# A change to a kernel

A Trainium2 kernel in raw Bass. Each change is traced through the code before it is run; then its result is given, and at the end why.

## The inputs

From the reference program:

~~~python
D_MODEL = 1024
BATCH = 1
SEQ = 512
DEPTH = 1
HEAD_DIM = 64
ATTN_WIDTH = D_MODEL // 2
ATTN_HEADS = ATTN_WIDTH // HEAD_DIM
MOBA_BLOCK = 256
MOBA_TOPK = 3
Q_CHUNK = 64
POOL_WIDTH = D_MODEL // 4
POOL_WINDOWS = (2, 4, 8, 16)
POOL_GROUPS = len(POOL_WINDOWS)
POOL_GROUP_DIM = POOL_WIDTH // POOL_GROUPS
CONV_WIDTH = D_MODEL // 4
CONV_KERNEL = 31
N_BRANCHES = 3
D_FF = -(-8 * D_MODEL // (3 * 256)) * 256
REL_BUCKETS = 32
REL_MAX_DIST = 128
EPS = 1e-6
NEG = -1e30
IN_WIDTH = 3 * ATTN_WIDTH + POOL_WIDTH + 2 * CONV_WIDTH + N_BRANCHES * D_MODEL
IN_SPLITS = [ATTN_WIDTH, 2 * ATTN_WIDTH, 3 * ATTN_WIDTH,
             3 * ATTN_WIDTH + POOL_WIDTH,
             3 * ATTN_WIDTH + POOL_WIDTH + 2 * CONV_WIDTH]
kernel_name = "hybrid_gated_moba_pool_conv_block"
_drawn_inputs = setup_inputs
def setup_inputs(seed: int = 0) -> dict:
    key = jax.random.key(seed)
    ks = jax.random.split(key, 20)
    def nrm(k, shape, s):
        return jax.random.normal(k, shape, jnp.float32) * s
    gd = POOL_GROUP_DIM
    return {
        "x": nrm(ks[0], (BATCH, SEQ, D_MODEL), 1.0),
        "pre_mix_g": 1.0 + nrm(ks[1], (DEPTH, D_MODEL), 0.1),
        "w_in": nrm(ks[2], (DEPTH, D_MODEL, IN_WIDTH), D_MODEL ** -0.5),
        "b_gate": nrm(ks[3], (DEPTH, N_BRANCHES * D_MODEL), 0.1),
        "w_attn_o": nrm(ks[4], (DEPTH, ATTN_WIDTH, D_MODEL), ATTN_WIDTH ** -0.5),
        "rel_bias": nrm(ks[5], (REL_BUCKETS, ATTN_HEADS), 0.5),
        "w_pool_g": nrm(ks[6], (DEPTH, POOL_GROUPS, gd, gd), gd ** -0.5),
        "pool_scale": 1.0 + nrm(ks[7], (DEPTH, POOL_WIDTH), 0.1),
        "w_pool_o": nrm(ks[8], (DEPTH, POOL_WIDTH, D_MODEL), POOL_WIDTH ** -0.5),
        "w_dw": nrm(ks[9], (DEPTH, CONV_KERNEL, CONV_WIDTH), CONV_KERNEL ** -0.5),
        "b_dw": nrm(ks[10], (DEPTH, CONV_WIDTH), 0.02),
        "conv_ln_g": 1.0 + nrm(ks[11], (DEPTH, CONV_WIDTH), 0.1),
        "conv_ln_b": nrm(ks[12], (DEPTH, CONV_WIDTH), 0.02),
        "w_conv_o": nrm(ks[13], (DEPTH, CONV_WIDTH, D_MODEL), CONV_WIDTH ** -0.5),
        "w_out": nrm(ks[14], (DEPTH, D_MODEL, D_MODEL), D_MODEL ** -0.5),
        "post_mix_g": 1.0 + nrm(ks[15], (DEPTH, D_MODEL), 0.1),
        "pre_ffn_g": 1.0 + nrm(ks[16], (DEPTH, D_MODEL), 0.1),
        "w_ffn_in": nrm(ks[17], (DEPTH, D_MODEL, 2 * D_FF), D_MODEL ** -0.5),
        "w_ffn_out": nrm(ks[18], (DEPTH, D_FF, D_MODEL), D_FF ** -0.5),
        "post_ffn_g": 1.0 + nrm(ks[19], (DEPTH, D_MODEL), 0.1),
    }
def setup_inputs(seed=0):
    import zlib
    import numpy as np
    out = dict(_drawn_inputs(seed))
    spreads = {}
    factors = {'b_dw': 2.787, 'conv_ln_b': 6.365}
    for name, (base, spread) in spreads.items():
        noise = np.random.default_rng([zlib.crc32(name.encode()), seed]).standard_normal(out[name].shape)
        drawn = base * np.exp(spread * noise) if base else spread * noise
        out[name] = __import__('jax').numpy.asarray(drawn.astype(out[name].dtype))
    for name, factor in factors.items():
        out[name] = (out[name] * factor).astype(out[name].dtype)
    return out
~~~

## The kernel

This version passes the check below. Parts that the changes do not touch are left out, as marked.

~~~python
import math
from contextlib import ExitStack
import numpy as np
import concourse.bass as bass
from concourse import mybir
F32 = mybir.dt.float32
F32R = mybir.dt.float32r
BF16 = mybir.dt.bfloat16
ALU = mybir.AluOpType
ACT = mybir.ActivationFunctionType
P = 128
SEQ = 512
D_MODEL = 1024
DFF = 2816
TOK = SEQ // P
KT = D_MODEL // P
# ... lines 17 to 26 left out
EPS = 1e-6
# ... lines 28 to 38 left out
FF_HALF = FF_TILES // 2
RING = 3
TOK_HALF = SEQ // 2
K_HALF = KT // 2
# ... lines 43 to 73 left out
V_PRE, V_GATE, V_PSCALE, V_BDW, V_LNG, V_LNB, V_DW = 0, 8, 32, 34, 36, 38, 40
# ... lines 75 to 77 left out
HEAD_ROWS = (slice(0, HEAD), slice(HEAD, P))
def in_ring(u):
    return u if u < U_OUT else u - 8
def build(nc, x, w_in, w_branch, w_out, w_ffn_in, w_ffn_out, vecs, post_mix_g, pre_ffn_g, post_ffn_g,
# ... lines 82 to 85 left out
    def at(name, kb, shape, dtype=F32):
        return nc.alloc_sbuf_tensor_at(name, [P] + shape, dtype, offset=base + int(kb * 1024))
# ... lines 88 to 90 left out
    h_hi = at("h_hi", 36, [KT, SEQ], F32R)
    h_lo = at("h_lo", 52, [KT, SEQ], F32R)
# ... lines 93 to 97 left out
    junk_x = at("junk_x", 76, [D_MODEL + 8], BF16)
# ... lines 99 to 105 left out
    x_tok = at("x_tok", 162, [TOK, D_MODEL + 8])
# ... lines 107 to 111 left out
    v_parts = at("v_parts", 158, [2, TOK, P], F32R)
    pT_hi = at("pT_hi", 162, [TOK, SEQ], F32R)
    pT_lo = at("pT_lo", 170, [TOK, SEQ], F32R)
# ... lines 115 to 123 left out
    x1 = at("x1", 180, [TOK, D_MODEL])
    gain = at("gain", 196, [D_MODEL])
    junk = at("junk", 200, [D_MODEL], BF16)
    xn = at("xn", 100, [2, D_MODEL])
    y_gain = at("y_gain", 108, [D_MODEL])
    gain_ffn = at("gain_ffn", 112, [D_MODEL])
    raw_pair = at("raw_pair", 0, [2, 2, 1024])
    g3_lo = at("g3_lo", 24, [2, SEQ], F32R)
    tm_hi = at("tm_hi", 68, [4, K_HALF, TOK_HALF], F32R)
# ... lines 133 to 139 stand in the diff
    g_sum = at("g_sum", 168, [2, SEQ])
    u22 = at("u22", 172, [2, TOK_HALF])
    ff_silu = at("ff_silu", 174, [2, SEQ])
    w_sum = at("w_sum", 196, [2, SEQ])
    s_hi = at("s_hi", 144, [RING, 2, TOK_HALF], F32R)
    s_lo = at("s_lo", 154, [RING, 2, TOK_HALF], F32R)
    c11 = at("c11", 36, [2, SEQ])
# ... lines 147 to 149 left out
    s3 = at("s3", 52, [FF_HALF, TOK_HALF])
    s2 = at("s2", 63, [FF_HALF, TOK_HALF])
    s1 = at("s1", 74, [FF_HALF, TOK_HALF])
    s4 = at("s4", 85, [FF_HALF, TOK_HALF])
# ... lines 154 to 165 left out
    stat = at("stat", 207.34375, [96])
    spare = at("spare", 207.75, [8])
    with ExitStack() as ctx:
        bank = [ctx.enter_context(nc.psum_tensor(f"bank{i}", [P, SEQ], F32)) for i in range(8)]
        def sem(name):
            return ctx.enter_context(nc.semaphore(name))
        raw_full = [sem(f"raw_full{i}") for i in range(RING)]
        x_full = [sem(f"x_full{i}") for i in range(TOK)]
        x1_full = [sem("x1_full0"), sem("x1_full1")]
        gain_full, vec_full, tab_full, pool_w_full = (
            sem("gain_full"), sem("vec_full"), sem("tab_full"), sem("pool_w_full"))
        bias_stored, bias_full, out_stored = sem("bias_stored"), sem("bias_full"), sem("out_stored")
        hi_done, lo_done, unit_done = sem("hi_done"), sem("lo_done"), sem("unit_done")
        ident_done, prep_done, pads_done, pool_w_split = (
            sem("ident_done"), sem("prep_done"), sem("pads_done"), sem("pool_w_split"))
        bias_filled, bias_spread = sem("bias_filled"), sem("bias_spread")
        sq_done, pool_tick, rstd_done, xn_done, xt_done = (
            sem("sq_done"), sem("pool_tick"), sem("rstd_done"), sem("xn_done"), sem("xt_done"))
        h_hi_done, h_lo_done = sem("h_hi_done"), sem("h_lo_done")
        const_full, low_rest_done, eps_put = sem("const_full"), sem("low_rest_done"), sem("eps_put")
        acc_act, acc_dve, qk_hi, k_zeroed = sem("acc_act"), sem("acc_dve"), sem("qk_hi"), sem("k_zeroed")
        s_full, s_read, exp_done, inv_done, p_ready = (
            sem("s_full"), sem("s_read"), sem("exp_done"), sem("inv_done"), sem("p_ready"))
        t_full, t_hi, t_read = sem("t_full"), sem("t_hi"), sem("t_read")
        vo_full, vo_hi, vo_read = sem("vo_full"), sem("vo_hi"), sem("vo_read")
        o_moved, o_summed = sem("o_moved"), sem("o_summed")
        conv_step, ln_act, ln_dve, ln_mm, ln_rstd, d_done, br_split, br_mm, br_act, br_ready = (
            sem("conv_step"), sem("ln_act"), sem("ln_dve"), sem("ln_mm"), sem("ln_rstd"), sem("d_done"),
            sem("br_split"), sem("br_mm"), sem("br_act"), sem("br_ready"))
        sums_done, sums_scaled = sem("sums_done"), sem("sums_scaled")
        mix_read, mix_part, mix_sum, m_hi, m_lo = sem("mix_read"), sem("mix_part"), sem("mix_sum"), sem("m_hi"), sem("m_lo")
        d0_full, d1_full, yg_done, x1_done, h2_hi, h2_lo, xt2_done = (
# ... lines 198 to 204 stand in the diff
        part_moved, u22_done, g_sum_done = sem("part_moved"), sem("u22_done"), sem("g_sum_done")
        u4_full, y1_full, c_gained, y_gained, out_ready = (
            sem("u4_full"), sem("y1_full"), sem("c_gained"), sem("y_gained"), sem("out_ready"))
        comb_step = [sem("comb_step0"), sem("comb_step1")]
        f_summed, s_hi_done, s_lo_done, p_moved, c_made = (
            sem("f_summed"), sem("s_hi_done"), sem("s_lo_done"), sem("p_moved"), sem("c_made"))
        block = ctx.enter_context(nc.Block())
# ... lines 212 to 224 left out
        def _(sp):
# ... lines 226 to 229 left out
            for t in range(TOK):
                sp.dma_start(x_tok[:, t, 0:D_MODEL], x[0, t * P:(t + 1) * P, :]).then_inc(x_full[t], 16)
            first = [COL_CONV + 256, COL_CONV, COL_CONV + 384, COL_CONV + 128, COL_POOL, COL_POOL + 128]
            for u, col in enumerate(first):
                if u in (RING, RING + 1):
                    sp.wait_ge(low_rest_done, u - RING + 1)
                load(u, u % RING, w_in[col // P], whole)
# ... lines 237 to 259 left out
            for m in range(KT):
                u = U_MIX + m
                load(u, u % RING, w_branch[m], whole)
                if m == 3:
                    sp.wait_ge(vo_read, 12)
                    sp.dma_start(x1[:, 0:2, :], x_tiles[:, 0:2, :]).then_inc(x1_full[0], 16)
            for n in range(8):
                u = U_OUT + n
                half, kp = n // 4, n % 4
                load(u, u % RING, w_out[half, kp], whole)
                if n == 7:
                    sp.wait_ge(m_lo, KT)
                    sp.dma_start(gain[:, :], bass.AP(post_mix_g.tensor, 0, [[0, P], [1, D_MODEL]])).then_inc(gain_full, 16)
                    sp.dma_start(gain_ffn[:, :], bass.AP(pre_ffn_g.tensor, 0, [[0, P], [1, D_MODEL]])).then_inc(gain_full, 16)
                    sp.dma_start(x1[:, 2:4, :], x_tiles[:, 2:4, :]).then_inc(x1_full[1], 16)
# ... lines 275 to 295 left out
            def down_src(ph, k, count):
                ks = slice(k, k + count)
                if ph == PH_P1:
                    return w_dn_k[:, ks, 0:SEQ]
# ... lines 300 to 303 left out
                return comb_k[{PH_P5: 0, PH_P6: 1, PH_P7: 2, PH_P4: 3}[ph]][:, ks, :]
            for n in range(DOWN_UNITS):
# ... lines 306 to 311 left out
                if n == 3:
                    sp.dma_start(gain[:, :], bass.AP(post_ffn_g.tensor, 0, [[0, P], [1, D_MODEL]])).then_inc(gain_full, 16)
# ... lines 314 to 319 left out
            for m, t in enumerate((2, 3, 0, 1)):
                for half in range(2):
                    sp.wait_ge(out_ready, 2 * m + half + 1)
                    sp.dma_start(out[0, t * P:(t + 1) * P, half * SEQ:(half + 1) * SEQ],
                                 x1[:, t, half * SEQ:(half + 1) * SEQ]).then_inc(out_stored, 16)
            sp.wait_ge(out_stored, 16 * 2 * TOK)
        @block.gpsimd
        def _(pool):
            pool.memset(ident[:, :], 0.0).then_inc(pool_tick, 1)
            pool.wait_ge(pool_tick, 1)
# ... lines 330 to 343 stand in the diff
            tick += 1
            pool.wait_ge(pool_tick, tick)
            for t in range(TOK):
                pool.wait_ge(sq_done, t + 1)
                pool.tensor_tensor(stat[:, 8 + t:9 + t], stat[:, t:t + 1], stat[:, 95:96], ALU.pow).then_inc(rstd_done, 1)
            for u in range(2):
                pool.wait_ge(hi_done, u + 1)
# ... lines 351 to 356 left out
            for bucket, near, far in bias_buckets():
                span = slice(P - 1 + near, P - 1 + far)
                pool.tensor_scalar(bias_vec[0:8, span], bias_vec[0:8, span], table[0:8, bucket:bucket + 1], None, ALU.mult)\
                    .then_inc(bias_spread, 1)
            n = POOL_PAD + SEQ
            def link(ins):
                nonlocal tick
                ins.then_inc(pool_tick, 1)
                tick += 1
                pool.wait_ge(pool_tick, tick)
            pool.wait_ge(pads_done, 2)
            for c in range(2):
                pool.wait_ge(acc_act, 3 + c)
                link(pool.tensor_tensor(sum_a[:, c, 1:n], u_pool[:, c, 1:n], u_pool[:, c, 0:n - 1], ALU.add))
                link(pool.tensor_tensor(sum_b[:, c, 3:n], sum_a[:, c, 3:n], sum_a[:, c, 1:n - 2], ALU.add))
            link(pool.tensor_tensor(sum_a[:, 1, 7:n], sum_b[:, 1, 7:n], sum_b[:, 1, 3:n - 4], ALU.add))
            pool.tensor_tensor(sum_b[64:P, 1, 15:n], sum_a[64:P, 1, 15:n], sum_a[64:P, 1, 7:n - 8], ALU.add)\
                .then_inc(sums_done, 1)
            comb_count = [0, 0]
            def comb_dma(to, src, rows, chain, add=False):
# ... lines 377 to 379 left out
                if add:
                    pool.dma_start(comb[to, rows, :], src, accum_op=ALU.add).then_inc(comb_step[chain], 16)
                else:
                    pool.dma_start(comb[to, rows, :], src).then_inc(comb_step[chain], 16)
            def combine(c):
                def rows_of(chain):
                    return slice((c + chain) * 2 * P, min((c + chain + 1) * 2 * P, FF_HALF * P))
                def low_of(chain):
                    r = rows_of(chain)
                    return slice(FF_HALF * P + r.start, FF_HALF * P + r.stop)
                for chain in range(2):
                    comb_dma(0, w_ffn_out[0, rows_of(chain), 0:SEQ], rows_of(chain), chain)
                for chain in range(2):
                    comb_dma(0, w_ffn_out[0, rows_of(chain), SEQ:], rows_of(chain), chain, add=True)
                for chain in range(2):
                    comb_dma(1, comb[0, rows_of(chain), :], rows_of(chain), chain)
                for chain in range(2):
                    comb_dma(1, w_ffn_out[0, low_of(chain), SEQ:], rows_of(chain), chain, add=True)
                for chain in range(2):
                    comb_dma(2, w_ffn_out[0, low_of(chain), SEQ:], rows_of(chain), chain)
                for chain in range(2):
                    comb_dma(2, w_ffn_out[0, rows_of(chain), SEQ:], rows_of(chain), chain, add=True)
                for chain in range(2):
                    comb_dma(3, comb[1, rows_of(chain), :], rows_of(chain), chain)
                for chain in range(2):
                    comb_dma(3, w_ffn_out[0, low_of(chain), 0:SEQ], rows_of(chain), chain, add=True)
            for c in range(0, COMB_CHUNKS, 2):
                combine(c)
            pool.wait_ge(ln_dve, 5)
            pool.tensor_tensor(stat[:, 68:72], stat[:, 64:68], stat[:, 88:92], ALU.pow).then_inc(ln_rstd, 1)
            for m in range(KT - 1):
                b = m % 2
                pool.wait_ge(mix_read, m + 1)
# ... lines 413 to 423 stand in the diff
                pool.wait_ge(pair_full[q], loads)
                if not isinstance(n, int) or n >= 1:
                    pool.wait_ge(blk_lo_done, n * GROUPS - 2)
                pool.tensor_tensor(w_sum[:, 0, :], m21, m22, ALU.add).then_inc(w_summed, 1)
                pool.wait_ge(w_summed, n * 3 + 1)
                if not isinstance(n, int) or n >= 1:
                    pool.wait_ge(last_summed, n)
# ... lines 431 to 438 left out
            for i, (c, half) in enumerate(((c11, 0), (c21, 0), (c22, 1))):
                for t in range(2):
                    pool.wait_ge(sq_done, 16 + 2 * i + t + 1)
                    pool.tensor_tensor(c[:, t, :], c[:, t, :], gain[:, half * SEQ:(half + 1) * SEQ], ALU.mult)\
                        .then_inc(c_gained, 1)
            def final_rstd(t):
                link(pool.tensor_scalar(stat[:, 56 + t:57 + t], stat[:, 48 + t:49 + t], 1.0 / D_MODEL,
                                        stat[:, 52 + t:53 + t], ALU.mult, ALU.add))
                pool.tensor_tensor(stat[:, 60 + t:61 + t], stat[:, 56 + t:57 + t], stat[:, 95:96], ALU.pow)\
                    .then_inc(rstd_done, 1)
            pool.wait_ge(sq_done, 16 + 6)
            link(pool.tensor_scalar(stat[:, 52:56], stat[:, 44:48], 1.0 / D_MODEL, EPS, ALU.mult, ALU.add))
            final_rstd(0)
            final_rstd(1)
            for t in (2, 3):
                pool.wait_ge(sq_done, 16 + 5 + t)
                final_rstd(t)
        @block.scalar
        def _(act):
            def hi(u, slot):
                act.wait_ge(raw_full[slot], _raw_count(u, slot))
                if not (isinstance(u, int) and u < RING):
                    act.wait_ge(unit_done, in_ring(u) - RING + 1 if isinstance(u, int) else u)
                act.activation(w_hi[:, ring_slot(u, slot), :], raw[:, slot, :], ACT.Copy).then_inc(hi_done, 1)
            def ring_slot(u, slot):
                return in_ring(u) % RING
            def hi_at(u, slot, hslot, loads, done):
                act.wait_ge(raw_full[slot], loads)
# ... lines 467 to 478 stand in the diff
                    act.wait_ge(eps_put, 1)
                square_sum(x_tok[:, t, 0:D_MODEL + 1], t, junk_x[:, 0:D_MODEL + 1])
            hi(0, 0)
            act.wait_ge(vec_full, 16)
            for k in range(KT):
                act.wait_ge(xt_done, TOK + k)
                act.activation(h_hi[:, k, :], bank[k][:, :], ACT.Copy, scale=vec[:, V_PRE + k:V_PRE + k + 1])\
# ... lines 486 to 488 left out
            act.activation(pool_w_hi[:, :, :], pool_w[:, :, :], ACT.Copy).then_inc(pool_w_split, 1)
            for u in range(FIRST_UNITS):
                hi(u + 2, (u + 2) % RING)
                if u in (0, 2):
                    act.wait_ge(unit_done, u + 1)
                    act.activation(conv_gate[:, u // 2, :], bank[u % RING][:, :], ACT.Tanh, scale=0.5).then_inc(acc_act, 1)
                if u >= 4:
                    act.wait_ge(unit_done, u + 1)
                    act.activation(u_pool[:, u - 4, POOL_PAD:], bank[u % RING][:, :], ACT.Copy).then_inc(acc_act, 1)
            def exp(p, i):
# ... lines 499 to 502 left out
                act.activation(prob[:, i % 2, 0:w], neg_logit[:, i % 2, 0:w], ACT.Exp, bias=neg_max[:, i:i + 1],
                               scale=-1.0, accum_out=row_sum[:, i:i + 1]).then_inc(exp_done, 1)
            def pT_hi_part(p, i):
# ... lines 506 to 509 left out
                act.activation(pT_hi[:, 0:qt + 1, qt * P:(qt + 1) * P],
                               bank[5 + i % 2][:, 0:(qt + 1) * P].rearrange("p (k c) -> p k c", c=P),
                               ACT.Copy).then_inc(t_hi, 1)
            def v_hi_part(p):
                act.wait_ge(vo_full, 3 * p + 1)
                for head, cols in enumerate(HEAD_ROWS):
                    ins = act.activation(v_parts[:, head, :, cols],
                                         bank[7][:, :].rearrange("p (k c) -> p k c", c=P)[:, :, cols], ACT.Copy)
                ins.then_inc(vo_hi, 1)
            def o_other_part(p, head):
                act.wait_ge(vo_full, 3 * p + 2 + head)
                act.activation(o_sum[HEAD_ROWS[head], :], bank[7][HEAD_ROWS[1 - head], :], ACT.Copy).then_inc(o_moved, 1)
            def o_hi_part(p, head):
                act.wait_ge(o_summed, 2 * p + 1 + head)
                rows = HEAD_ROWS[head]
                act.activation(br_hi[rows, p, :], o_sum[rows, :], ACT.Copy).then_inc(vo_hi, 1)
            def pair_steps(p, last):
                for j in range(PAIR_UNITS):
# ... lines 528 to 568 left out
                    elif j == 2:
                        act.wait_ge(acc_dve, 2 * p + 3)
                        act.activation(vT[:, :], bank[j % RING][:, :], ACT.Copy).then_inc(acc_act, 1)
# ... lines 572 to 575 left out
            def branch_steps(j):
                if j == 0:
                    act.wait_ge(conv_step, 2 * CONV_K)
                    act.wait_ge(d_done, 2)
                    act.activation(t1[:, :, :], conv_acc[:, :, :], ACT.Copy).then_inc(ln_act, 1)
                if j == 1:
                    act.wait_ge(ln_dve, 2)
                    act.activation(t3[:, :, :], conv_acc[:, :, :], ACT.Square).then_inc(ln_act, 1)
                    act.wait_ge(ln_act, 2)
                    act.activation(t1[:, :, :], t3[:, :, :], ACT.Copy).then_inc(ln_act, 1)
                if j == 7:
                    act.wait_ge(ln_dve, 7)
                    for c in range(2):
                        act.activation(conv_acc[:, c, :], conv_acc[:, c, :], ACT.Identity,
                                       scale=vec[:, V_LNG + c:V_LNG + c + 1],
                                       bias=vec[:, V_LNB + c:V_LNB + c + 1]).then_inc(ln_act, 1)
                    act.wait_ge(ln_act, 6)
                    act.activation(t3[:, :, :], conv_acc[:, :, :], ACT.Tanh, scale=0.5).then_inc(ln_act, 1)
                if j == 6:
                    act.activation(t1[:, :, :], d_pool[:, :, :], ACT.Copy).then_inc(ln_act, 1)
                if j == 8:
                    for c in range(2):
                        act.wait_ge(br_mm, c + 1)
                        act.activation(br_hi[:, 4 + c, :], bank[5 + c][:, :], ACT.Copy,
                                       scale=vec[:, V_PSCALE + c:V_PSCALE + c + 1]).then_inc(br_act, 1)
                    act.wait_ge(ln_dve, 9)
                    act.activation(br_hi[:, 6:8, :], t3[:, :, :], ACT.Copy, scale=0.5).then_inc(br_act, 1)
# ... lines 603 to 605 left out
            def merged_hi(m):
                act.wait_ge(mix_sum, m + 1)
                act.activation(h_hi[:, m, :], mix[:, m % 2, 0, :], ACT.Copy).then_inc(m_hi, 1)
            def wo_hi_part(n):
                u = U_OUT + n
                half, kp = divmod(n, 4)
                act.wait_ge(raw_full[u % RING], 16 * (u // RING + 1))
                act.activation(wo_hi[half][:, 2 * kp:2 * kp + 2, :], k2(raw[:, u % RING, :]), ACT.Copy).then_inc(hi_done, 1)
# ... lines 614 to 622 left out
                if m == KT - 1:
                    wo_hi_part(2)
                    wo_hi_part(3)
                if m:
                    merged_hi(m - 1)
            merged_hi(7)
            act.wait_ge(mix_read, KT)
# ... lines 630 to 648 stand in the diff
            sq_y(1)
# ... lines 650 to 657 stand in the diff
            sq_x(3)
            h2_hi_part(2)
            h2_hi_part(3)
            def ff_silu_part(j, q, src):
                if not isinstance(j, int) or j >= 2:
                    act.wait_ge(u_read, j - 1)
                act.activation(ff_silu[:, q, :], src, ACT.Silu).then_inc(silu_done, 1)
            def x12_part():
                for m, t in enumerate((2, 3)):
                    act.wait_ge(h2_lo, 2 * t + 1)
                    act.activation(t_sum[:, 2, :, m * P:(m + 1) * P],
                                   bank[D0[t]][:, :].rearrange("p (k c) -> p k c", c=P), ACT.Copy).then_inc(x12_moved, 1)
            def t_hi_part(i, made):
                act.wait_ge(t_made, made)
                act.activation(tm_hi[:, i, :, :], t_sum[:, i, :, :], ACT.Copy).then_inc(t_hi_done, 1)
            def blocks_hi(group, q):
# ... lines 674 to 681 left out
                act.activation(dst, src, ACT.Copy).then_inc(blk_hi_done, 1)
# ... lines 683 to 699 left out
            def down_hi(n):
# ... lines 701 to 703 left out
                used = slice(0, SEQ * len(down_steps(n)))
                act.activation(w_hi[:, down_slot(n), used], raw[:, u % RING, used], ACT.Copy).then_inc(hi_done, 1)
            def s_hi_part(n):
                for ph, k, i, count in down_loads(n):
                    ks = slice(k, k + count)
                    to = s_hi[:, n % RING, i:i + count, :]
                    if ph == PH_P1:
                        act.wait_ge(u_read, 2 * (k + count) - 1)
                        ins = act.activation(to, f_even[:, ks, 0:TOK_HALF], ACT.Copy)
# ... lines 713 to 729 left out
            def pair_steps(n, q, more):
# ... lines 731 to 742 left out
                act.activation(g_sum[:, q, 0:TOK_HALF], bank[x][:, 0:TOK_HALF], ACT.Copy).then_inc(part_moved, 1)
# ... lines 744 to 749 left out
                act.activation(u22[:, q, :], bank[z][:, 0:TOK_HALF], ACT.Copy).then_inc(part_moved, 1)
                act.wait_ge(prod_done, n * PRODUCTS + PR_P6)
                act.activation(g_sum[:, q, TOK_HALF:], bank[x][:, 0:TOK_HALF], ACT.Copy).then_inc(part_moved, 1)
# ... lines 753 to 772 left out
            for n in range(2, DOWN_UNITS):
# ... lines 774 to 777 left out
                if n == down_done(PH_P1) + 2:
                    act.wait_ge(prod_done, PRODUCTS * FF_PAIRS)
                    for t in range(2):
                        act.activation(c11[:, t, :], bank[DOWN_BANKS[PH_P1][t]][:, :], ACT.Copy).then_inc(p_moved, 1)
# ... lines 782 to 793 left out
                if n == down_done(PH_P5) + 1:
                    for t in range(2):
# ... lines 796 to 799 left out
                        act.activation(c22[:, t, :], bank[DOWN_BANKS[PH_P5][t]][:, :], ACT.Copy).then_inc(p_moved, 1)
# ... lines 801 to 808 left out
        def _(dve):
# ... lines 810 to 816 left out
            def wo_lo_part(n):
                u = U_OUT + n
                half, kp = divmod(n, 4)
                ks = slice(2 * kp, 2 * kp + 2)
                lo(wo_lo[half][:, ks, :], u % RING, (k2(raw[:, u % RING, :]), wo_hi[half][:, ks, :].bitcast(F32)), u + 1)
            dve.memset(x_tok[:, :, D_MODEL:D_MODEL + 1], math.sqrt(D_MODEL * EPS)).then_inc(eps_put, 1)
# ... lines 823 to 826 left out
            for t in range(TOK):
                dve.wait_ge(rstd_done, t + 1)
                dve.tensor_scalar(x_tok[:, t, 0:D_MODEL], x_tok[:, t, 0:D_MODEL], stat[:, 8 + t:9 + t],
                                  math.sqrt(D_MODEL), ALU.mult, ALU.mult).then_inc(xn_done, 1)
# ... lines 831 to 840 left out
            dve.tensor_scalar(half_bias[:, :], vec[:, V_GATE:V_GATE + GATES], 0.5, None, ALU.mult).then_inc(prep_done, 1)
            dve.tensor_scalar(half_dw[:, :], vec[:, V_DW:V_DW + 2 * CONV_K], 0.5, None, ALU.mult).then_inc(prep_done, 1)
# ... lines 843 to 845 left out
            for u in range(FIRST_UNITS):
                lo_int(u + 2)
                if u in (1, 3):
# ... lines 849 to 851 left out
                    dve.scalar_tensor_tensor(out=u_conv[:, c, CONV_PAD:], in0=conv_gate[:, c, :], scalar=1.0,
                                             in1=bank[u % RING][:, :], op0=ALU.add, op1=ALU.mult).then_inc(acc_dve, 1)
                if u == 4:
                    dve.wait_ge(acc_dve, 2)
                    dve.wait_ge(prep_done, 4)
                    for c in range(2):
                        w = c * CONV_K + CONV_K - 1
                        dve.tensor_scalar(conv_acc[:, c, :], u_conv[:, c, CONV_PAD:], half_dw[:, w:w + 1],
                                          vec[:, V_BDW + c:V_BDW + c + 1], ALU.mult, ALU.add).then_inc(conv_step, 1)
            dve.wait_ge(pads_done, 2)
            dve.wait_ge(const_full, 16)
            def taps(p, s0):
                for s in (s0, s0 + 1):
                    tap = 10 * p + s
                    for c in range(2):
                        dve.wait_ge(conv_step, 2 * tap + (2 + c - 1))
                        dve.scalar_tensor_tensor(out=conv_acc[:, c, :], in0=u_conv[:, c, bass.ds(tap + 2, SEQ)],
                                                 scalar=half_dw[:, bass.ds(tap + c * CONV_K, 1)],
                                                 in1=conv_acc[:, c, :], op0=ALU.mult, op1=ALU.add).then_inc(conv_step, 1)
# ... lines 871 to 902 left out
            def o_sum_part(p, head):
                dve.wait_ge(o_moved, 2 * p + 1 + head)
                rows = HEAD_ROWS[head]
                dve.tensor_tensor(o_sum[rows, :], bank[7][rows, :], o_sum[rows, :], ALU.add).then_inc(o_summed, 1)
# ... lines 907 to 911 left out
            def pool_diff(part):
# ... lines 913 to 917 left out
                dve.tensor_tensor(s_[rows, :, POOL_PAD:POOL_PAD + 16], s_[rows, :, POOL_PAD:POOL_PAD + 16],
                                  ratio[rows, :, :], ALU.mult).then_inc(sums_scaled, 1)
# ... lines 920 to 979 left out
            def branch_steps(j):
# ... lines 981 to 992 left out
                if j == 3:
                    dve.wait_ge(ln_mm, 2)
                    dve.tensor_scalar(t3[:, 0, :], bank[6][:, :], EPS, None, ALU.add).then_inc(ln_dve, 1)
                if j == 5:
                    dve.wait_ge(ln_mm, 3)
                    dve.tensor_copy(stat[:, 64:68], bank[7][:, 0:SEQ:P]).then_inc(ln_dve, 1)
# ... lines 999 to 1011 left out
                if j == 8:
                    dve.wait_ge(ln_act, 7)
                    dve.scalar_tensor_tensor(out=t3[:, :, :], in0=t3[:, :, :], scalar=1.0, in1=conv_acc[:, :, :],
                                             op0=ALU.add, op1=ALU.mult).then_inc(ln_dve, 2)
# ... lines 1016 to 1031 left out
            def merged_lo(m):
                dve.wait_ge(m_hi, m + 1)
                dve.tensor_tensor(h_lo[:, m, :], mix[:, m % 2, 0, :], h_hi[:, m, :].bitcast(F32), ALU.subtract)\
                   .then_inc(m_lo, 1)
            for m in range(KT):
# ... lines 1037 to 1046 left out
                for i in range(3):
                    ins = dve.scalar_tensor_tensor(out=mix[:, m % 2, i, :], in0=gate[:, KT * i + m, :], scalar=1.0,
                                                   in1=bank[MIX_BANK[m % 2] + i][:, :], op0=ALU.add, op1=ALU.mult)
                ins.then_inc(mix_read, 1)
                if m == KT - 1:
                    dve.wait_ge(mix_read, KT)
                    dve.tensor_tensor(mix[:, 1, 0, :], mix[:, 1, 0, :], mix[:, 1, 1, :], ALU.add).then_inc(mix_part, 1)
                    dve.wait_ge(mix_part, 1)
                    dve.wait_ge(mix_sum, KT - 1)
                    dve.tensor_tensor(mix[:, 1, 0, :], mix[:, 1, 0, :], mix[:, 1, 2, :], ALU.add).then_inc(mix_sum, 1)
# ... lines 1057 to 1062 left out
            def residual(t):
                if t == 0:
                    dve.wait_ge(gain_full, 32)
                else:
                    dve.wait_ge(x1_done, t)
                if t % 2 == 0:
                    dve.wait_ge(x1_full[t // 2], 16)
                dve.wait_ge(sq_done, TOK + 3 * t + 1)
                dve.tensor_tensor(y_gain[:, 0:SEQ], bank[D0[t]][:, :], gain[:, 0:SEQ], ALU.mult).then_inc(yg_done, 1)
                dve.wait_ge(sq_done, TOK + 3 * t + 2)
                dve.tensor_tensor(y_gain[:, SEQ:], bank[D1[t]][:, :], gain[:, SEQ:], ALU.mult).then_inc(yg_done, 1)
                dve.wait_ge(yg_done, 2 * t + 2)
                dve.wait_ge(rstd_done, TOK + 2 * t + 1)
                dve.scalar_tensor_tensor(out=x1[:, t, :], in0=y_gain[:, :], scalar=stat[:, 32 + t:33 + t],
                                         in1=x1[:, t, :], op0=ALU.mult, op1=ALU.add).then_inc(x1_done, 1)
            def norm_x1(t):
                dve.wait_ge(rstd_done, TOK + 2 * t + 2)
                if t >= 2:
                    dve.wait_ge(xt2_done, t - 1)
                dve.scalar_tensor_tensor(out=xn[:, t % 2, :], in0=x1[:, t, :], scalar=stat[:, 40 + t:41 + t],
                                         in1=gain_ffn[:, :], op0=ALU.mult, op1=ALU.mult).then_inc(xn_done, 1)
            def h2_lo_part(t):
                for q, b in enumerate((D0[t], D1[t])):
                    dve.wait_ge(h2_hi, 2 * t + q + 1)
                    dve.tensor_tensor(h_lo[:, 4 * q:4 * q + 4, t * P:(t + 1) * P],
                                      bank[b][:, :].rearrange("p (k c) -> p k c", c=P),
                                      h_hi[:, 4 * q:4 * q + 4, t * P:(t + 1) * P].bitcast(F32), ALU.subtract)\
                       .then_inc(h2_lo, 1)
            residual(0)
            norm_x1(0)
            lo_int(U_FF)
            residual(1)
            norm_x1(1)
            lo_int(U_FF + 1)
            h2_lo_part(0)
# ... lines 1098 to 1105 stand in the diff
            def plain_prod(j, u_bank):
                dve.wait_ge(unit_done, in_ring(U_FF + 2 * j + 1) + 1)
                dve.wait_ge(silu_done, j + 1)
                dve.tensor_tensor((f_odd if j % 2 else f_even)[:, j // 2, :], ff_silu[:, j % 2, :], bank[u_bank][:, :],
# ... lines 1110 to 1122 stand in the diff
                       .then_inc(t_made, 1)
                for t in (2, 3):
                    dve.tensor_tensor(t_sum[:, 2, :, cols[t]], tiles_of(D1[t]), t_sum[:, 2, :, cols[t]], ALU.subtract)\
                       .then_inc(t_made, 1)
                for t in (2, 3):
# ... lines 1128 to 1134 stand in the diff
                dve.wait_ge(t_hi_done, count)
                dve.tensor_tensor(tm_lo[:, i, :, :], t_sum[:, i, :, :], tm_hi[:, i, :, :].bitcast(F32), ALU.subtract)\
                   .then_inc(t_lo_done, 1)
            def blocks_lo(n, group, q):
                dve.wait_ge(blk_hi_done, n * GROUPS + (group + 1))
                if group == 0:
                    dst, src, part = blk_lo[:, 0, :], raw_pair[:, 0, q, 0:SEQ], blk_hi[:, 0, :]
# ... lines 1142 to 1144 left out
                    dst, src, part = blk_lo[:, 3:5, :], raw_pair[:, :, q, 0:SEQ], blk_hi[:, 3:5, :]
                else:
                    dst, src, part = g3_lo[:, :, :], raw_pair[:, :, q, SEQ:], g3_hi[:, :, :]
                dve.tensor_tensor(dst, src, part.bitcast(F32), ALU.subtract).then_inc(blk_lo_done, 1)
            def last_weight_sum(n, q):
                dve.wait_ge(w_summed, n * 3 + 3)
                dve.wait_ge(blk_lo_done, n * GROUPS + 1)
# ... lines 1152 to 1158 stand in the diff
            blocks_lo(0, 0, 0)
            t_lo_part(0, 1)
            blocks_lo(0, 1, 0)
            t_lo_part(1, 2)
            last_weight_sum(0, 0)
            t_lo_part(2, 3)
            blocks_lo(0, 2, 0)
            t_lo_part(3, 4)
            plain_prod(1, FFB[3])
            def pair_end(n, q, jp):
# ... lines 1169 to 1172 left out
                dve.tensor_tensor(f[:, jp, 0:TOK_HALF], ff_silu[:, q, 0:TOK_HALF], bank[x][:, 0:TOK_HALF], ALU.mult)
                dve.wait_ge(u22_done, n + 1)
                dve.tensor_tensor(f[:, jp, TOK_HALF:], ff_silu[:, q, TOK_HALF:], u22[:, q, :], ALU.mult).then_inc(u_read, 1)
            def pair_steps(n, q, more, jp_done):
# ... lines 1177 to 1189 left out
                dve.tensor_tensor(g_sum[:, q, TOK_HALF:], bank[z][:, 0:TOK_HALF], g_sum[:, q, TOK_HALF:], ALU.add)
                dve.wait_ge(prod_done, n * PRODUCTS + PR_P7)
                dve.tensor_tensor(u22[:, q, :], bank[x][:, 0:TOK_HALF], u22[:, q, :], ALU.add).then_inc(u22_done, 1)
# ... lines 1193 to 1198 left out
                dve.tensor_tensor(g_sum[:, q, 0:TOK_HALF], bank[y][:, 0:TOK_HALF], g_sum[:, q, 0:TOK_HALF], ALU.add)\
# ... lines 1200 to 1202 left out
            def down_lo(n):
                u = U_DOWN + n
                dve.wait_ge(hi_done, u + 1)
                used = slice(0, SEQ * len(down_steps(n)))
                dve.tensor_tensor(w_lo[:, down_slot(n), used], raw[:, u % RING, used],
                                  w_hi[:, down_slot(n), used].bitcast(F32), ALU.subtract).then_inc(lo_done, 1)
            def s_lo_part(n):
                done = down_split_count(n - 1)
                for m, (ph, k, i, count) in enumerate(down_loads(n)):
                    ks = slice(k, k + count)
# ... lines 1213 to 1234 left out
            def token_sum(m):
                which, piece = divmod(m, PIECES)
                ks = slice(2 * piece, min(2 * piece + 2, FF_HALF))
                if which == SUM_S3:
                    dve.tensor_tensor(s3[:, ks, :], f11[:, ks, :], f21[:, ks, :], ALU.add).then_inc(f_summed, 1)
                elif which == SUM_S2:
                    dve.wait_ge(f_summed, SUM_S3 * PIECES + piece + 1)
                    dve.tensor_tensor(s2[:, ks, :], f22[:, ks, :], s3[:, ks, :], ALU.subtract).then_inc(f_summed, 1)
                elif which == SUM_S1:
                    dve.tensor_tensor(s1[:, ks, :], f21[:, ks, :], f22[:, ks, :], ALU.subtract).then_inc(f_summed, 1)
                else:
                    dve.wait_ge(f_summed, SUM_S2 * PIECES + piece + 1)
                    dve.tensor_tensor(s4[:, ks, :], s2[:, ks, :], f12[:, ks, :], ALU.add).then_inc(f_summed, 1)
            def add_product(c, ph):
                for t in range(2):
                    dve.tensor_tensor(c[:, t, :], bank[DOWN_BANKS[ph][t]][:, :], c[:, t, :], ALU.add).then_inc(c_made, 1)
# ... lines 1251 to 1254 left out
            def add_x1(c, i, t, half):
                cols, r = slice(half * SEQ, (half + 1) * SEQ), 60 + (t + 2) % TOK
                dve.scalar_tensor_tensor(out=x1[:, t, cols], in0=c[:, i, :], scalar=stat[:, r:r + 1],
                                         in1=x1[:, t, cols], op0=ALU.mult, op1=ALU.add).then_inc(out_ready, 1)
# ... lines 1259 to 1281 left out
            for t in range(2):
                dve.wait_ge(rstd_done, 12 + t + 1)
# ... lines 1284 to 1286 left out
            for t in range(2):
                dve.wait_ge(sq_done, 22 + t + 1)
                dve.scalar_tensor_tensor(out=c12[:, t, :], in0=bank[DOWN_BANKS[PH_P3][t]][:, :], scalar=-1.0,
                                         in1=gain[:, SEQ:], op0=ALU.mult, op1=ALU.mult).then_inc(y_gained, 1)
                dve.wait_ge(rstd_done, 14 + t + 1)
# ... lines 1292 to 1295 left out
        def _(pe):
# ... lines 1297 to 1331 left out
            for u in range(FIRST_UNITS):
# ... lines 1333 to 1335 left out
                unit(u % RING, bank[u % RING], h_hi, h_lo, before_k=first_k(u) if u < 2 else None).then_inc(unit_done, 1)
# ... lines 1337 to 1368 left out
            def pair_steps(p, last):
                for j in range(PAIR_UNITS):
# ... lines 1371 to 1378 left out
                    unit(j % RING, bank[j % RING], h_hi, h_lo).then_inc(unit_done, 1)
# ... lines 1380 to 1447 left out
            for m in range(KT):
# ... lines 1449 to 1457 left out
                for i, ks in enumerate((range(0, 4), range(4, 6), range(6, 8))):
                    if m == 0 and i:
                        pe.wait_ge(br_ready, 1 + i)
                    for k in ks:
                        ins = mm3(bank[MIX_BANK[m % 2] + i][:, :], w_hi[:, u % RING, k * P:(k + 1) * P],
                                  w_lo[:, u % RING, k * P:(k + 1) * P], br_hi[:, k, :], br_lo[:, k, :],
                                  k == ks[0], k == ks[-1])
                ins.then_inc(unit_done, 1)
            def out_tile(half, t, ks):
                dst = bank[(D0, D1)[half][t]]
                for k in ks:
                    if half == 0 and t == 0:
                        pe.wait_ge(m_lo, k + 1)
                    if t == 0 and k % 2 == 0:
                        pe.wait_ge(lo_done, U_OUT + 4 * half + k // 2 + 1)
                    ts = slice(t * P, (t + 1) * P)
                    ins = mm3(dst[:, :], h_hi[:, k, ts], h_lo[:, k, ts], wo_hi[half][:, k, :], wo_lo[half][:, k, :],
                              k == 0, k == KT - 1)
                return ins
            def turn_x1(t):
                pe.wait_ge(xn_done, TOK + t + 1)
                for k in range(KT):
                    b = bank[(D0[t], D1[t])[k // 4]]
# ... lines 1481 to 1485 left out
            out_tile(0, 0, range(6, 8)).then_inc(d0_full, 1)
            out_tile(0, 1, range(6, 8)).then_inc(d0_full, 1)
            pe.wait_ge(mix_read, KT)
            out_tile(0, 2, range(KT)).then_inc(d0_full, 1)
            out_tile(1, 0, range(KT)).then_inc(d1_full, 1)
            out_tile(1, 1, range(KT)).then_inc(d1_full, 1)
            out_tile(0, 3, range(KT)).then_inc(d0_full, 1)
            turn_x1(0)
            out_tile(1, 2, range(KT)).then_inc(d1_full, 1)
            turn_x1(1)
            out_tile(1, 3, range(KT)).then_inc(d1_full, 1)
            def ff_slot(e):
# ... lines 1498 to 1503 stand in the diff
                    if n == 0:
                        pe.wait_ge(lo_done, U_FF + e + 1)
                    ins = unit(ff_slot(e), bank[FFB[e]], h_hi, h_lo, cols=cols)
                    if n == 1:
                        ins.then_inc(unit_done, 1)
            def ff_unit(j, odd, slot, dst, count):
                pe.wait_ge(lo_done, count)
                if not isinstance(j, int) or j >= 2:
                    pe.wait_ge(u_read if odd else silu_done, j - 1)
                unit(slot, bank[dst], h_hi, h_lo).then_inc(unit_done, 1)
            for e in range(3, 2 * FF_PLAIN):
                ff_unit(e // 2, e % 2, ff_slot(e), FFB[e % 4], U_FF + e + 1)
            def product(block, lhs, b, first):
                w1, w2 = (blk_hi[:, block, :], blk_lo[:, block, :]) if block < 5 else (g3_hi[:, block - 5, :], g3_lo[:, block - 5, :])
                for k in range(K_HALF):
                    ins = mm3(bank[b][:, 0:TOK_HALF], w1[:, k * P:(k + 1) * P], w2[:, k * P:(k + 1) * P],
                              lhs[0][:, k, :], lhs[1][:, k, :], first and k == 0, k == K_HALF - 1, resumed=True)
                ins.then_inc(prod_done, 1)
            def tokens(ks, cols):
                return h_hi[:, ks, cols], h_lo[:, ks, cols]
            def mixed(i):
                return tm_hi[:, i, :, :], tm_lo[:, i, :, :]
            x11 = tokens(slice(0, K_HALF), slice(0, TOK_HALF))
            x21 = tokens(slice(K_HALF, KT), slice(0, TOK_HALF))
            x22 = tokens(slice(K_HALF, KT), slice(TOK_HALF, SEQ))
            def pair_products(n, q, tokens_summed=True):
# ... lines 1530 to 1534 left out
                if not tokens_summed:
                    pe.wait_ge(t_lo_done, 1)
                product(1, mixed(0), z, True)
                pe.wait_ge(part_moved, n * 3 + 1)
                if not tokens_summed:
                    pe.wait_ge(t_lo_done, 2)
# ... lines 1541 to 1545 left out
                if not tokens_summed:
                    pe.wait_ge(t_lo_done, 3)
# ... lines 1548 to 1551 left out
                if not tokens_summed:
                    pe.wait_ge(t_lo_done, 4)
# ... lines 1554 to 1601 left out
D0, D1 = [6, 7, 0, 1], [2, 3, 4, 5]
# ... lines 1603 to 1609 left out
        for half in range(2):
# ... lines 1611 to 1646 left out
~~~

## The check

Each version is built for the chip and then run in the instruction-level simulator with its race detector on. The run must end, and the outputs must be finite and agree with the reference within bounds. A version can fail by a data race, a semaphore race, a deadlock, NaN or inf, wrong values, a read of memory that it has not written, or a refusal by the build. The simulator fills memory that was never written with NaN and refuses most reads of bytes that still belong to an earlier tile.

## Change 1, to the kernel above

~~~diff
--- before.py
+++ after.py
@@ -133,7 +133,7 @@
     tm_lo = at("tm_lo", 84, [4, K_HALF, TOK_HALF], F32R)
     f_even = at("f_even", 100, [FF_HALF, SEQ])
     f_odd = at("f_odd", 122, [FF_HALF, SEQ])
-    t_sum = at("t_sum", 104, [4, K_HALF, TOK_HALF])
+    t_sum = at("t_sum", 116, [4, K_HALF, TOK_HALF])
     blk_hi = at("blk_hi", 144, [5, SEQ], F32R)
     blk_lo = at("blk_lo", 154, [5, SEQ], F32R)
     g3_hi = at("g3_hi", 164, [2, SEQ], F32R)
@@ -198,7 +198,7 @@
             sem("d0_full"), sem("d1_full"), sem("yg_done"), sem("x1_done"), sem("h2_hi"), sem("h2_lo"),
             sem("xt2_done"))
         silu_done, u_read = sem("silu_done"), sem("u_read")
-        x_rebuilt, x12_moved, t_made, t_hi_done, t_lo_done = sem("x_rebuilt"), sem("x12_moved"), sem("t_made"), sem("t_hi_done"), sem("t_lo_done")
+        x_kept, x12_moved, t_made, t_hi_done, t_lo_done = sem("x_kept"), sem("x12_moved"), sem("t_made"), sem("t_hi_done"), sem("t_lo_done")
         pair_full = [sem("pair_full0"), sem("pair_full1")]
         w_summed, last_summed, blk_hi_done, blk_lo_done, prod_done = (
             sem("w_summed"), sem("last_summed"), sem("blk_hi_done"), sem("blk_lo_done"), sem("prod_done"))
@@ -330,14 +330,6 @@
             pool.affine_select(out=ident[:, :], in_=ident[:, :], compare_op=ALU.not_equal, fill=1.0, base=0,
                                pattern=[[-1, P]], channel_multiplier=1).then_inc(ident_done, 1)
             tick = 1
-            def rsqrt(col_in, col_tmp, col_out, mult, eps):
-                nonlocal tick
-                pool.tensor_scalar(stat[:, col_tmp:col_tmp + 1], stat[:, col_in:col_in + 1], mult, eps,
-                                   ALU.mult, ALU.add).then_inc(pool_tick, 1)
-                tick += 1
-                pool.wait_ge(pool_tick, tick)
-                return pool.tensor_tensor(stat[:, col_out:col_out + 1], stat[:, col_tmp:col_tmp + 1],
-                                          stat[:, 95:96], ALU.pow)
             pool.memset(bias_vec[0:8, 0:P - 1], 8 * MASKED).then_inc(bias_filled, 1)
             pool.memset(bias_vec[0:8, P - 1:], 8.0).then_inc(bias_filled, 1)
             pool.memset(stat[:, 88:96], -0.5).then_inc(pool_tick, 1)
@@ -413,11 +405,16 @@
                 link(pool.tensor_tensor(mix[:, b, 0, :], mix[:, b, 0, :], mix[:, b, 1, :], ALU.add))
                 pool.tensor_tensor(mix[:, b, 0, :], mix[:, b, 0, :], mix[:, b, 2, :], ALU.add).then_inc(mix_sum, 1)
             for t in range(TOK):
+                pool.wait_ge(sq_done, TOK + 3 * t + 1)
+                link(pool.tensor_scalar(stat[:, 24 + t:25 + t], stat[:, 12 + t:13 + t], 4 * EPS, None, ALU.add))
                 pool.wait_ge(sq_done, TOK + 3 * t + 2)
-                link(pool.tensor_tensor(stat[:, 24 + t:25 + t], stat[:, 12 + t:13 + t], stat[:, 16 + t:17 + t], ALU.add))
-                rsqrt(24 + t, 28 + t, 32 + t, 1.0 / D_MODEL, 4 * EPS).then_inc(rstd_done, 1)
+                link(pool.tensor_tensor(stat[:, 28 + t:29 + t], stat[:, 24 + t:25 + t], stat[:, 16 + t:17 + t], ALU.add))
+                pool.tensor_tensor(stat[:, 32 + t:33 + t], stat[:, 28 + t:29 + t], stat[:, 95:96], ALU.pow)\
+                    .then_inc(rstd_done, 1)
                 pool.wait_ge(sq_done, TOK + 3 * t + 3)
-                rsqrt(20 + t, 36 + t, 40 + t, 1.0 / D_MODEL, EPS).then_inc(rstd_done, 1)
+                link(pool.tensor_scalar(stat[:, 36 + t:37 + t], stat[:, 20 + t:21 + t], EPS, None, ALU.add))
+                pool.tensor_tensor(stat[:, 40 + t:41 + t], stat[:, 36 + t:37 + t], stat[:, 95:96], ALU.pow)\
+                    .then_inc(rstd_done, 1)
             def weight_sums(n, q, loads):
                 m11, m12 = raw_pair[:, 0, q, 0:SEQ], raw_pair[:, 0, q, SEQ:]
                 m21, m22 = raw_pair[:, 1, q, 0:SEQ], raw_pair[:, 1, q, SEQ:]
@@ -467,12 +464,13 @@
                 act.wait_ge(unit_done, done)
                 act.activation(w_hi[:, hslot, :], raw[:, slot, :], ACT.Copy).then_inc(hi_done, 1)
             nsq = 0
-            def square_sum(in_, col, scrap):
+            over_model = 1.0 / math.sqrt(D_MODEL)
+            def square_sum(in_, col, scrap, scale=1.0):
                 nonlocal nsq
                 if nsq:
                     act.wait_ge(sq_done, nsq)
                 nsq += 1
-                act.activation(scrap, in_, ACT.Square, accum_out=stat[:, col:col + 1]).then_inc(sq_done, 1)
+                act.activation(scrap, in_, ACT.Square, scale=scale, accum_out=stat[:, col:col + 1]).then_inc(sq_done, 1)
             for t in range(TOK):
                 act.wait_ge(x_full[t], 16)
                 if t == 0:
@@ -630,19 +628,24 @@
             for n in range(4, 8):
                 wo_hi_part(n)
             act.wait_ge(m_lo, KT)
+            def sq_y_half(t, half):
+                act.wait_ge((d0_full, d1_full)[half], t + 1)
+                square_sum(bank[(D0, D1)[half][t]][:, :], 12 + 4 * half + t, junk[:, 0:SEQ], over_model)
             def sq_y(t):
-                act.wait_ge(d0_full, t + 1)
-                square_sum(bank[D0[t]][:, :], 12 + t, junk[:, 0:SEQ])
-                act.wait_ge(d1_full, t + 1)
-                square_sum(bank[D1[t]][:, :], 16 + t, junk[:, 0:SEQ])
+                sq_y_half(t, 0)
+                sq_y_half(t, 1)
             def sq_x(t):
                 act.wait_ge(x1_done, t + 1)
-                square_sum(x1[:, t, :], 20 + t, junk[:, :])
+                square_sum(x1[:, t, :], 20 + t, junk[:, :], over_model)
             def h2_hi_part(t):
                 act.wait_ge(xt2_done, t + 1)
                 for q, b in enumerate((D0[t], D1[t])):
                     act.activation(h_hi[:, 4 * q:4 * q + 4, t * P:(t + 1) * P],
                                    bank[b][:, :].rearrange("p (k c) -> p k c", c=P), ACT.Copy).then_inc(h2_hi, 1)
+            def keep_tokens(t):
+                for i, b in ((0, D0[t]), (3, D1[t])):
+                    act.activation(t_sum[:, i, :, t * P:(t + 1) * P],
+                                   bank[b][:, :].rearrange("p (k c) -> p k c", c=P), ACT.Copy).then_inc(x_kept, 1)
             sq_y(0)
             sq_x(0)
             hi_int(U_FF)
@@ -650,8 +653,11 @@
             sq_x(1)
             hi_int(U_FF + 1)
             h2_hi_part(0)
-            sq_y(2)
+            sq_y_half(2, 0)
+            keep_tokens(0)
+            sq_y_half(2, 1)
             h2_hi_part(1)
+            keep_tokens(1)
             sq_x(2)
             hi_int(U_FF + 2)
             sq_y(3)
@@ -1098,8 +1104,8 @@
             residual(2)
             h2_lo_part(1)
             norm_x1(2)
+            residual(3)
             lo_int(U_FF + 2)
-            residual(3)
             norm_x1(3)
             h2_lo_part(2)
             h2_lo_part(3)
@@ -1110,13 +1116,9 @@
                                   ALU.mult).then_inc(u_read, 1)
             def tiles_of(b):
                 return bank[b][:, :].rearrange("p (k c) -> p k c", c=P)
-            def rebuild_first_tokens():
-                for i, ks in ((0, slice(0, K_HALF)), (3, slice(K_HALF, KT))):
-                    dve.tensor_tensor(t_sum[:, i, :, :], h_hi[:, ks, 0:TOK_HALF].bitcast(F32),
-                                      h_lo[:, ks, 0:TOK_HALF].bitcast(F32), ALU.add).then_inc(x_rebuilt, 1)
             def token_sums():
                 cols = {2: slice(0, P), 3: slice(P, 2 * P)}
-                dve.wait_ge(x_rebuilt, 1)
+                dve.wait_ge(x_kept, 4)
                 dve.wait_ge(x12_moved, 2)
                 for t in (2, 3):
                     dve.tensor_tensor(t_sum[:, 0, :, cols[t]], tiles_of(D0[t]), t_sum[:, 0, :, cols[t]], ALU.subtract)\
@@ -1128,7 +1130,6 @@
                     dve.wait_ge(t_made, t - 1)
                     dve.tensor_tensor(t_sum[:, 1, :, cols[t]], tiles_of(D1[t]), t_sum[:, 0, :, cols[t]], ALU.subtract)\
                        .then_inc(t_made, 1)
-                dve.wait_ge(x_rebuilt, 2)
                 dve.wait_ge(t_made, 6)
                 dve.tensor_tensor(t_sum[:, 3, :, :], t_sum[:, 3, :, :], t_sum[:, 1, :, :], ALU.subtract).then_inc(t_made, 1)
             def t_lo_part(i, count):
@@ -1152,7 +1153,6 @@
                 dve.tensor_tensor(raw_pair[:, 0, q, 0:SEQ], raw_pair[:, 0, q, SEQ:], w_sum[:, 1, :], ALU.subtract)\
                    .then_inc(last_summed, 1)
             dve.wait_ge(h2_lo, 2 * TOK)
-            rebuild_first_tokens()
             token_sums()
             lo_int(U_FF + 3)
             plain_prod(0, FFB[1])
@@ -1498,6 +1498,8 @@
                 return in_ring(U_FF + e) % RING
             for n, (cols, ready) in enumerate(((slice(0, 256), 4), (slice(256, 512), 8))):
                 pe.wait_ge(h2_lo, ready)
+                if n == 0:
+                    pe.wait_ge(x_kept, 4)
                 for e in range(3):
                     if n == 0 and e:
                         turn_x1(e + 1)
~~~

### Trace

1. Hunks in order.
- `t_sum` moves from 104 to 116 KiB.
- The semaphore `x_rebuilt` becomes `x_kept`.
- Pool's `rsqrt` helper goes. The `stat` columns 24–43 are computed with the 1/D_MODEL factor already inside the sums.
- `square_sum` gains `scale`, with `over_model = 1/32`.
- ACT's `sq_y` splits into `sq_y_half`. The new `keep_tokens(t)` copies banks D0[t] and D1[t] to `t_sum[:, 0]` and `t_sum[:, 3]`.
- ACT's order gains `keep_tokens(0)` between the halves of `sq_y(2)` and `keep_tokens(1)` after `h2_hi_part(1)`.
- On DVE, `residual(3)` moves ahead of `lo_int(U_FF + 2)`.
- `rebuild_first_tokens` and its two waits are removed, and `x_kept >= 4` is added.
- PE waits for `x_kept >= 4` before the first FFN units.

2. Statistics. Square(x/32) summed gives sum/1024, which is the old `mult`. For y, col 24 = col 12 + 4·EPS, then col 28 = col 24 + col 16, then pow into col 32. This equals the old mean + 4·EPS. For x1, col 36 = col 20 + EPS, then pow into col 40. The x_tok calls keep scale 1.0. `link` closes each read after write on Pool. Later `square_sum` calls outside the diff keep scale 1.0, and the later Pool lines still multiply by `1.0 / D_MODEL`. The values agree.

3. The `sq_done` numbering. After TOK = 4, the y halves and x of token 0 give 5, 6, 7 and token 1 gives 8, 9, 10. For token 2, half 0 gives 11, half 1 gives 12 and `sq_x(2)` gives 13. `keep_tokens` increments only `x_kept`, so Pool's new wait at TOK+3t+1 (11 for t=2) names half 0. `rstd_done` still rises by two per token. `link` increments only `pool_tick`. The counts hold.

4. Space. `t_sum` is 4·4·256·4 = 16 KiB, so it now spans 116–132. `xn` is 100–108, `y_gain` 108–112 and `gain_ffn` 112–116. The early copies therefore miss all three, where the old address would have hit them. `f_even` is 100–122 and `f_odd` 122–144. `plain_prod(0)` writes 100–102, which is clear. `plain_prod(1)` writes `f_odd[:, 0]`, 122–124, which is the upper half of `t_sum[:, 1]` (120–124).

5. Does that last write overtake a reader? ACT's four copies are closed by `t_lo_part(3, 4)`, which waits for `t_hi_done >= 4` first. DVE's own read in `t_lo_part(1, 2)` precedes it by four engine instructions on a strict FIFO queue, with no explicit `t_lo_done` wait. The Trainium skill says VectorE's queue is strict FIFO and that an instruction drains before the next starts. Its warning concerns reads after writes, which this is not. This is a small residual doubt.

6. Who owned 116–132 before? The addresses of `wo_hi`, `wo_lo`, `gate` and the branch buffers are left out. `keep_tokens(0)` runs after `xt2_done >= 1`, while `out_tile(1, 2)` or `out_tile(1, 3)` may still read `wo_hi[1]`. The printed lines do not decide whether this overlaps.

7. Deadlock from the new PE wait. `x_kept` reaches 4 after `keep_tokens(1)`, which needs `xt2_done >= 2` and d0/d1 counts of 3. PE issues those (`turn_x1(1)`, `out_tile(1, 2)`) before the new wait. ACT's `sq_y_half(2, 1)` needs d1_full 3, also earlier. DVE's `residual(3)` needs `sq_done` 14 and 15 from `sq_y(3)`, issued after `hi_int(U_FF + 2)`. That hi step needs ring slots already released by PE and DVE as far as the printed lines show. No cycle appears.

8. PE against `keep_tokens`. D0 = [6,7,0,1] and D1 = [2,3,4,5], so the copies read banks 6, 2, 7, 3. Meanwhile `out_tile(1, 2)` writes bank 4 and `out_tile(1, 3)` bank 5. The first FFN bank writes wait for `x_kept >= 4`. `turn_x1(2)` and `turn_x1(3)` write banks 0, 4, 1, 5. PE is closed off.

9. DVE against `keep_tokens`. `h2_lo_part(0)` waits for `h2_hi >= 1`, reads bank 6, waits for `h2_hi >= 2`, then reads bank 2. ACT issues `h2_hi_part(0)` (h2_hi = 2), `sq_y_half(2, 0)` on bank 0, then `keep_tokens(0)` reading banks 6 and 2. Its waits are `xt2_done`, `d0_full >= 3` and `sq_done >= 10`. Is any of these a signal that DVE finished bank 6? `sq_done` is ACT's own, and `d0_full >= 3` comes from PE's earlier tiles. No `h2_lo` wait stands there.

10. Token 1. `h2_hi_part(1)` raises h2_hi to 4, and `keep_tokens(1)` reads banks 7 and 3 at once. DVE's `h2_lo_part(1)` reads the same banks after `h2_hi >= 3` and `>= 4`. It sits behind `residual(2)`, which needs rstd_done 9 from `sq_done >= 12`. Neither order is forced: ACT and DVE may read bank 7 over all 128 partitions at the same time.

11. Are two reads harmless? The Trainium skill's PSUM page says two engines on one bank and quadrant collide, ScalarE read with VectorE read included, with wrong data and an error. The surrounding code orders such pairs. `residual` waits for `sq_done` TOK+3t+1 before multiplying the bank, although it needs no value from that sum at that point. `x12_part` waits for `h2_lo, 2 * t + 1` before ACT reads bank D0[t] again. `keep_tokens` has no counterpart.

12. Data for `token_sums`. `t_sum[0]` and `t_sum[3]` for tokens 0 and 1 fill both 128-column halves. Four increments meet `x_kept >= 4`. The removed wait for `x_rebuilt >= 2` covered `t_sum[3]`, and the 4 now covers it too. The values are the bank originals of the hi+lo sum.

13. Weighing. Values, counts and progress hold. The unordered ACT and DVE reads of banks 6, 2, 7 and 3 come first in time. The `f_odd` overlap on one queue is weaker and later. The forecast is a PSUM bank conflict, reported as a data race. The remaining doubt is whether the detector counts two reads.

Verdict before the run: it fails with a data race (chance of passing: 27 in 100).

### Result

The version failed with a data race.

~~~text
PsumBankConflict: PSUM bank conflict (core 0): DVE READ(bank6) and the earlier Activation READ(bank6) both use PSUM bank 6, partitions 0-31, and nothing orders them: the earlier instruction is Activation instruction #245 and engine DVE is only synchronized with Activation instructions through #242.
Prior Instruction I-1321 : ACT Activation out=[dt.float32@t_sum_99_set:[[4096, 128], [256, 4], [1, 128]]] in=[dt.float32@bank6_set:[[512, 128], [1, 512]], 0, 1, 0] func=ActivationFunctionType.Copy  update:S[x_kept]++1
Current Instruction I-2720 : DVE TensorTensor wait:S[h2_hi]>=1 out=[dt.float32r@h_lo_53_set:[[4096, 128], [512, 4], [1, 128]]] in=[dt.float32@bank6_set:[[512, 128], [1, 512]], dt.float32@h_hi_52_set:[[4096, 128], [512, 4], [1, 128]]] op=AluOpType.subtract  update:S[h2_lo]++1
~~~

## Trying a fix

Steps 9 to 11 found it: Activation #245 is the bank 6 copy in `keep_tokens(0)`, and DVE's `h2_lo_part(0)` is ordered only through #242. Each copy needs its bank's `h2_lo` count. Step 5's `f_odd` overwrite gets its own wait, as `last_weight_sum` has.

~~~diff
--- before.py
+++ after.py
@@ -645,4 +645,5 @@
             def keep_tokens(t):
                 for i, b in ((0, D0[t]), (3, D1[t])):
+                    act.wait_ge(h2_lo, 2 * t + 1 + i // 3)
                     act.activation(t_sum[:, i, :, t * P:(t + 1) * P],
                                    bank[b][:, :].rearrange("p (k c) -> p k c", c=P), ACT.Copy).then_inc(x_kept, 1)
@@ -1165,4 +1166,5 @@
             blocks_lo(0, 2, 0)
             t_lo_part(3, 4)
+            dve.wait_ge(t_lo_done, 4)
             plain_prod(1, FFB[3])
             def pair_end(n, q, jp):
~~~

The copies of banks 6, 2, 7 and 3 now wait for `h2_lo` 1 to 4, so each follows DVE's read. DVE reaches count 4 through `residual(2)`, whose sums 11 and 12 ACT issues before `keep_tokens(1)`; no cycle appears. The `t_lo_done` wait counts only earlier DVE work. The main risk left is the new 116 KiB address against `wo_hi`, `wo_lo` or `gate`, whose places are left out. Chance of passing: 82 in 100.

The patched version passed the check.

The run confirms the `h2_lo` waits (the patched version was not run on a chip). They cure the read against read conflict by a true order and keep the change. ACT now waits for `h2_lo_part`, and through it for `residual(2)`, before it goes on. The `t_lo_done` wait was not tested alone, so it is not shown to be needed and may be more order than needed.

## Why change 1 failed

The Trainium skill's PSUM page decides the case: a ScalarE read and a VectorE read of one bank and quadrant collide when they overlap in time, so something has to order them. Before the change ACT read the transposed tokens 0 and 1 from their banks just once. `rebuild_first_tokens` made their copy in SBUF from `h_hi` and `h_lo`. A run on a chip would be harmed if the reads overlap: the skill measured `PSUM_COLLISION`, and the colliding readers mostly got wrong data.

The trace in hindsight. The forecast was right. Steps 9 and 11 decided it: step 9 found no `h2_lo` wait before `keep_tokens(0)`, and step 11 applied the read-with-read collision rule. The open doubt of step 13, "whether the detector counts two reads", is settled: it does.

Step 5 is false where it says that an instruction "drains before the next starts" without exception: the skill says that a next operation that is not held starts earlier. Its count of four instructions between holds. The patched version puts a wait there, so its pass does not tell whether the order on one queue was enough.

Step 4 is false where it says that the copies at the old address would have hit all three buffers: `keep_tokens` writes only `t_sum[:, 0]` and `t_sum[:, 3]`, which at 104 are 104–108 and 116–120, so they would have hit only `xn`.

Step 6 rested on left-out buffer addresses. The patched version keeps `t_sum` at 116 and passed, which closes that doubt for the simulator, with the copies placed after `h2_lo_part`.

To carry over. When a change adds an access to a PSUM bank, look for a wait that orders it against each access of another engine to the same bank and quadrant that could overlap it in time. Two reads need this order too, as here between a second ScalarE read and the VectorE read that an earlier increment had already released.
